# A change to a kernel

A Trainium2 kernel in Tile. Each change is traced through the code before it is run; then its result is given, and at the end why.

## The inputs

From the reference program:

~~~python
D_MODEL = 1024
BATCH = 1
SEQ = 512
DEPTH = 1
CHUNK = 64
EPS = 1e-6
HG_HEADS = 8
HG_DK = 128
HG_DV = D_MODEL // HG_HEADS
HG_WIDTH_K = HG_HEADS * HG_DK
HG_WIDTH_V = HG_HEADS * HG_DV
GDN_QK_HEADS = 8
GDN_V_HEADS = 16
GDN_DK = 128
GDN_DV = 128
GDN_WIDTH_K = GDN_QK_HEADS * GDN_DK
GDN_WIDTH_V = GDN_V_HEADS * GDN_DV
CONV_K = 4
D_FF = 2816
IN_SIZES = (HG_WIDTH_K, HG_WIDTH_K, HG_WIDTH_V, HG_WIDTH_V,
            GDN_WIDTH_K, GDN_WIDTH_K, GDN_WIDTH_V, GDN_V_HEADS, GDN_V_HEADS, GDN_WIDTH_V,
            D_MODEL, D_MODEL)
IN_WIDTH = sum(IN_SIZES)
kernel_name = "hgrn2_gdn_gated_macaron_block"
_drawn_inputs = setup_inputs
def setup_inputs(seed: int = 0) -> dict:
    key = jax.random.key(seed)
    ks = jax.random.split(key, 20)
    f32 = jnp.float32
    L = DEPTH
    def dense(k, shape):
        return jax.random.normal(k, shape, f32) * shape[-2] ** -0.5
    def gain(k, shape):
        return 1.0 + 0.05 * jax.random.normal(k, shape, f32)
    A = jax.random.uniform(ks[8], (L, GDN_V_HEADS), f32, 1.0, 16.0)
    dt = jnp.exp(jax.random.uniform(ks[9], (L, GDN_V_HEADS), f32, math.log(1e-3), math.log(1e-1)))
    dt_bias = dt + jnp.log(-jnp.expm1(-dt))
    return {
        "x": jax.random.normal(ks[0], (BATCH, SEQ, D_MODEL), f32),
        "ffn1_norm": gain(ks[1], (L, D_MODEL)),
        "ffn1_w_in": dense(ks[2], (L, D_MODEL, 2 * D_FF)),
        "ffn1_w_out": dense(ks[3], (L, D_FF, D_MODEL)),
        "mix_norm": gain(ks[4], (L, D_MODEL)),
        "w_in": dense(ks[5], (L, D_MODEL, IN_WIDTH)),
        "hgrn_lb_logits": 0.5 * jax.random.normal(ks[6], (L + 1, HG_WIDTH_K), f32),
        "hgrn_out_norm": gain(ks[7], (L, HG_DV)),
        "gdn_conv_w": 0.5 * jax.random.normal(ks[10], (L, CONV_K, 2 * GDN_WIDTH_K + GDN_WIDTH_V), f32),
        "gdn_a_log": jnp.log(A),
        "gdn_dt_bias": dt_bias,
        "gdn_out_norm": gain(ks[11], (L, GDN_DV)),
        "w_branch_hgrn": dense(ks[12], (L, HG_WIDTH_V, D_MODEL)),
        "w_branch_gdn": dense(ks[13], (L, GDN_WIDTH_V, D_MODEL)),
        "w_out": dense(ks[14], (L, D_MODEL, D_MODEL)),
        "ffn2_norm": gain(ks[15], (L, D_MODEL)),
        "ffn2_w_in": dense(ks[16], (L, D_MODEL, 2 * D_FF)),
        "ffn2_w_out": dense(ks[17], (L, D_FF, D_MODEL)),
        "final_norm": gain(ks[18], (D_MODEL,)),
    }
def setup_inputs(seed=0):
    import zlib
    import numpy as np
    out = dict(_drawn_inputs(seed))
    spreads = {}
    factors = {'hgrn_lb_logits': 3.155, 'hgrn_out_norm': 3.602, 'gdn_out_norm': 3.592, 'ffn2_norm': 3.122}
    for name, (base, spread) in spreads.items():
        noise = np.random.default_rng([zlib.crc32(name.encode()), seed]).standard_normal(out[name].shape)
        drawn = base * np.exp(spread * noise) if base else spread * noise
        out[name] = __import__('jax').numpy.asarray(drawn.astype(out[name].dtype))
    for name, factor in factors.items():
        out[name] = (out[name] * factor).astype(out[name].dtype)
    return out
~~~

## The kernel

This version passes the check below. Parts that the changes do not touch are left out, as marked.

~~~python
from contextlib import ExitStack, nullcontext
import numpy as np
import concourse.bass as bass
import concourse.tile as tile
from concourse import mybir
F32 = mybir.dt.float32
F32R = mybir.dt.float32r
I32 = mybir.dt.int32
AF = mybir.ActivationFunctionType
ALU = mybir.AluOpType
PSUM = bass.MemoryType.PSUM
DRAM = bass.MemoryType.DRAM
P = 128
T = 512
NT = T // P
D = 1024
KD = D // P
FF = 2816
KF = FF // P
EPS = 1e-6
HH = 8
QH = 8
VH = 16
C_F1, C_MX, C_F2, C_FN, C_HN, C_GN, C_LB, C_CV = 0, 8, 16, 24, 32, 33, 34, 50
C_N = C_CV + 32 * 4
LEVELS = (1, 2, 4, 8, 16)
DENSE = (
    "F0 Q0 F1 Q1 B0 F2 Q2 F3 Q3 B1 D0 F4 Q4 F5 Q5 B2 F6 Q6 F7 Q7 B3 "
    "k0 q0 k1 q1 y0 y1 y2 y3 v0 v1 y4 y5 y6 y7 k2 q2 v2 v3 z0 z1 k3 q3 v4 v5 z2 z3 k4 q4 v6 v7 z4 z5 "
# ... lines 30 to 37 stand in the diff
KEEP = 2
STAY = (15,)
CONVS = 7
SLACK = 0.8
LAG = dict(raw=3.5, gb=6.5, nb=6, m=7, out=5, back=6)
EASE = 2.5
LANES = {"a": 2, "b": 2, "d": 1, "e": 1}
class Desk:
    def __init__(self, **places):
        self.left, self.at, self.idle, self.now = dict(places), {}, {}, 0.0
        self.busy, self.asked, self.cur = [], [], None
    def start(self, rank, gen):
# ... lines 50 to 52 left out
    def fire(self, event):
        self.at[event] = self.cur.t
    def put(self, tag, n=1):
        self.left[tag] += n
    def resume(self, th):
        was, self.cur = self.cur, th
        th.want = next(th.gen, None)
        if th.want is not None:
# ... lines 61 to 63 left out
            elif th.want[0] == "use":
                self.busy.append(th)
            else:
                self.asked.append(th)
        self.cur = was
    def settle(self):
        again = True
        while again:
            again = False
            for th in sorted(self.asked, key=lambda th: th.rank):
                kind, *what = th.want
                if kind == "on" and all(e in self.at for e in what):
                    th.t = max([th.t] + [self.at[e] + 0.1 for e in what])
                elif kind == "get" and self.left[what[0]] >= what[1]:
                    self.left[what[0]] -= what[1]
# ... lines 79 to 85 left out
    def run(self):
        self.settle()
        while self.busy:
            ready = {}
            for th in self.busy:
                e = th.want[1]
                r = th.t + (SLACK if e == "PE" and th.rank[0] < 9 else 0)
                ready.setdefault(e, []).append((r, th))
            t, e = min((max(self.idle.get(e, 0.0), min(r for r, _ in w)), e) for e, w in ready.items())
            th = min((th for r, th in ready[e] if r <= t), key=lambda th: th.want[3:] or th.rank)
            self.now = t
            self.idle[e] = th.t = t + th.want[2]
            self.busy.remove(th)
            self.resume(th)
            self.settle()
        assert not self.asked, [(th.rank, th.want) for th in self.asked]
def body(tc, xT, cst, sqc, hmask, dta, w1o, w1a, w2a, wt, wn, wab, wbh, wbg, wo, w1b, w2b, yT, dbg=None):
    nc = tc.nc
    pe, act, dve, pool, sp = nc.tensor, nc.scalar, nc.vector, nc.gpsimd, nc.sync
    ctx = ExitStack()
    cp = ctx.enter_context(tc.tile_pool(name="cp", bufs=1))
    wp = ctx.enter_context(tc.tile_pool(name="wp", bufs=1))
    psd = ctx.enter_context(tc.tile_pool(name="psd", bufs=2, space=PSUM))
    psc = ctx.enter_context(tc.tile_pool(name="psc", bufs=1, space=PSUM))
    dr = ctx.enter_context(tc.tile_pool(name="dr", bufs=1, space=DRAM))
    cp.tile([P, 96], F32, name="edge")
    h = cp.tile([P, KD, T], F32, name="h")
    uh = cp.tile([P, KD, T], F32R, name="uh")
    ul = cp.tile([P, KD, T], F32R, name="ul")
    acc = cp.tile([P, T], F32, name="acc")
    rbc = cp.tile([P, T], F32, name="rbc")
    cs = cp.tile([P, 256], F32, name="cs")
    sq = cp.tile([P, 3, P], F32, name="sq")
    ident, tri, strict = sq[:, 0], sq[:, 1], sq[:, 2]
    hm = cp.tile([P, 5, 64], F32, name="hm")
    dtab = cp.tile([P, 32], F32, name="dtab")[:16, :2]
    ones = cp.tile([P, P], F32, name="ones")
    dve.memset(ones, 1.0)
    mhalf = cp.tile([P, 16], F32, name="mhalf")
    dve.memset(mhalf, -0.5)
    rcols = cp.tile([P, 16], F32, name="rcol")
    rcol, rhalf = rcols[:, 0:4], rcols[:, 8:12]
    def slab(src):
        f = src.shape[-1]
        lo = wp.tile([P, 512], F32R, tag="wlo", name="wlo", bufs=WB)
        hi = wp.tile([P, 512], F32R, tag="whi", name="whi", bufs=WB)
        raw = wp.tile([P, 512], F32, tag="raw", name="raw", bufs=RB)
        sp.dma_start(raw[:, :f], src)
        with tc.high_priority():
            act.copy(hi[:, :f], raw[:, :f])
            dve.tensor_tensor(lo[:, :f], raw[:, :f], hi[:, :f].bitcast(F32), op=ALU.subtract)
        return hi, lo
    def mm3(pt, ah, al, bh, bl, first, last):
        pe.matmul(pt, ah, bh, start=first, stop=False)
        pe.matmul(pt, ah, bl, start=False, stop=False)
        pe.matmul(pt, al, bh, start=False, stop=last)
    def dense(src, nk, xs, m=P, n=T, lane=None):
        if lane is None:
            pt = psd.tile([P, T], F32, tag="mm", name="pmm")
        else:
            pt = psc.tile([P, T], F32, tag="p" + lane, name="pmm", bufs=LANES[lane])
        k = 0
        while k < nk:
            w = min(512 // m, nk - k)
            hi, lo = slab(src[:, k * m:(k + w) * m])
            for i in range(w):
                a, b = xs(k + i)
                mm3(pt[:m, :n], hi[:, i * m:(i + 1) * m], lo[:, i * m:(i + 1) * m], a, b,
                    k + i == 0, k + i == nk - 1)
            k += w
        return pt
    def ux(k):
        return uh[:, k], ul[:, k]
    def prep(kt, c0):
        g = cs[:, c0 + kt:c0 + kt + 1]
# ... lines 161 to 167 stand in the diff
        s = pl.tile([P, T], F32, tag=tag, name="sqt", bufs=bufs)
        act.activation(s, h[:, kt], AF.Square)
# ... lines 170 to 230 stand in the diff
                sp.dma_start(spill[d], h[:, d])
            if c0 is not None:
                prep(d, c0)
# ... lines 234 to 321 stand in the diff
                              start=True, stop=True)
                act.copy(rbc[:, c], pb[:, :256])
# ... lines 324 to 345 stand in the diff
    pe, act, dve, pool, sp = nc.tensor, nc.scalar, nc.vector, nc.gpsimd, nc.sync
    cs, ident, tri, strict, hm, ones, mhalf = (e[k] for k in ("cs", "ident", "tri", "strict", "hm", "ones", "mhalf"))
    uh, ul, rbc, rcols, rcol, rhalf, h = (e[k] for k in ("uh", "ul", "rbc", "rcols", "rcol", "rhalf", "h"))
    psc, dr, dense, slab, wp, mm3, ux, hd, dbg = (
        e[k] for k in ("psc", "dr", "dense", "slab", "wp", "mm3", "ux", "hd", "dbg"))
    wt, wn, wab, wbh, wbg, wo, dta, psd = (e[k] for k in ("wt", "wn", "wab", "wbh", "wbg", "wo", "dtab", "psd"))
    def ps(name, lane="d"):
        return psc.tile([P, T], F32, tag="p" + lane, name=name, bufs=LANES[lane])
    def v3(ap, a):
        return ap.rearrange("p (a b) -> p a b", a=a)
    def bc(ap, n):
        return ap.unsqueeze(2).to_broadcast([ap.shape[0], ap.shape[1], n])
    def mid(ap, n):
        return ap.unsqueeze(1).to_broadcast([ap.shape[0], n, ap.shape[1]])
    def alloc(tag, bufs):
        def f(name, shape=(P, T), dt=F32):
            return mp.tile(list(shape), dt, tag=tag, name=name, bufs=bufs)
        return f
    op = [alloc(f"op{i}", 1) for i in range(8)]
    ta = alloc("ta", TA)
    tm = alloc("tm", 6)
    places = {}
    for size, names in ((1024, "n2:2 gz:2 fs:1 ut:1"), (512, "kn:3 gm:1 qm:2 gb:2 ln:1 at:4 vb:4 t64:2 on:2"),
# ... lines 369 to 374 left out
    lb0, lb1 = cs[:, C_LB:C_LB + 8], cs[:, C_LB + 8:C_LB + 16]
    lm = mp.tile([P, 8, 8], F32, name="lm")
    dve.tensor_tensor(lm[:, 0], lb0, lb1, op=ALU.max)
    dve.tensor_tensor(lm[:, 1], lb0, lm[:, 0], op=ALU.subtract)
    dve.tensor_tensor(lm[:, 2], lb1, lm[:, 0], op=ALU.subtract)
    act.activation(lm[:, 1:3], lm[:, 1:3], AF.Exp)
    dve.tensor_tensor(lm[:, 3], lm[:, 1], lm[:, 2], op=ALU.add)
    dve.reciprocal(lm[:, 3], lm[:, 3])
    cf = mp.tile([P, 8, 8], F32, name="cf")
# ... lines 384 to 386 left out
    dve.tensor_tensor(cf[:, 0], lm[:, 4], cf[:, 1], op=ALU.add)
# ... lines 388 to 491 left out
        dve.tensor_tensor(qs, pt, rbc, op=ALU.mult)
# ... lines 493 to 495 left out
        act.activation(th, qs, AF.Tanh, scale=0.5)
# ... lines 497 to 503 left out
    def h_f(i, pt):
# ... lines 505 to 507 left out
        fs = ta("fs")
        dve.tensor_tensor(fs, pt, rbc, op=ALU.mult)
        D.put("mm")
        yield A(512)
        act.activation(fs, fs, AF.Tanh, scale=0.5)
# ... lines 513 to 529 left out
    def h_head(i):
# ... lines 531 to 542 left out
        pd = [ps("pd", ln_), ps("pd2", ln_)]
# ... lines 544 to 549 left out
        at = place("on", "ah", (P, NT, P), 8)
# ... lines 551 to 574 left out
        fl, held = f, "at"
# ... lines 576 to 591 left out
                pl_ = ps("pl", ln_)
# ... lines 593 to 671 left out
        on = place(tag_o, "hon", (P, NT, P), 4)
# ... lines 673 to 682 left out
        dve.tensor_tensor(rho, rho, rcol, op=ALU.mult)
# ... lines 684 to 692 left out
        pt = ps("pt")
# ... lines 694 to 699 left out
        act.activation(oh, pt, AF.Copy, scale=gn)
        yield V(560)
        dve.scalar_tensor_tensor(ol, pt, gn, oh.bitcast(F32), op0=ALU.mult, op1=ALU.subtract)
# ... lines 703 to 726 left out
        act.activation(th, y, AF.Tanh, scale=0.5)
# ... lines 728 to 756 left out
        pt = ps("ptk", "e")
# ... lines 758 to 856 left out
        vb = G["vb"][u % 3 * 2 + i]
        yield T_(.5)
        pt = ps("ptv", "e")
# ... lines 860 to 886 left out
        lo, hi = slice(0, 64), slice(64, 128)
# ... lines 888 to 937 left out
        kq, kn, at, ut, sm = (st[k] for k in ("kq", "kn", "at", "ut", "sm"))
        vb = G["vb"][u % 3 * 2:u % 3 * 2 + 2]
# ... lines 940 to 983 left out
            pw = ps("pw", "b")
# ... lines 985 to 1071 left out
        dve.tensor_tensor(g, pt, rbc, op=ALU.mult)
        D.put("mm")
        yield A(512)
        act.activation(g, g, AF.Tanh, scale=0.5)
# ... lines 1076 to 1084 left out
        dve.tensor_tensor(o, pt, rbc, op=ALU.mult)
# ... lines 1086 to 1088 left out
        act.activation(g, o, AF.Tanh, scale=0.5)
# ... lines 1090 to 1100 left out
    def gate(key, g, t, o):
        yield "get", "thg", 1
        yield A(300)
        th = places["thg"]("thg", (P, 256))
        act.activation(th, o, AF.Tanh, scale=rhalf[:, t:t + 1])
        yield V(256)
        dve.scalar_tensor_tensor(g[:, t], th, 1.0, o, op0=ALU.add, op1=ALU.mult)
        D.put("thg")
        D.put("mm")
        if t == 3:
            D.fire(key)
    def operand(k, wait, get, make):
        yield "on", *wait
        if get:
            yield "get", get, 2
        yield "on", ("od", k), *([("so", k - 2)] if k > 10 else [])
        yield "get", "ta", 1
        yield S
        og = ta("og")
        sp.dma_start(og, od[k])
        yield "lag", LAG["back"]
        if k > 8:
            yield "on", "projected"
        yield *A(512), 1
        a, b = so[k] = make()
        act.copy(a, og)
        yield *V(512), 1
        dve.tensor_tensor(b, og, a.bitcast(F32), op=ALU.subtract)
        D.put("ta")
        D.fire(("so", k))
# ... lines 1131 to 1156 left out
        dve.scalar_tensor_tensor(g, g, 1.0, pts[d], op0=ALU.add, op1=ALU.mult)
# ... lines 1158 to 1182 left out
                    pts[d] = psd.tile([P, T], F32, tag="mm", name="pmm")
# ... lines 1184 to 1189 left out
    so, ms, pts = [None] * VH, [None] * 8, {}
    stay = dict.fromkeys(STAY)
    wbgs = [(d, q) for q in range(4) for d in (0, 1)] + [(d, q) for d in range(2, 8) for q in range(4)]
    G = {"kq": [hv[:, i].rearrange("p (c a b) -> p c a b", c=NT, a=2) for i in range(3)]}
    st = [{} for _ in range(8)]
    hq, hf, hv_, hg_ = {}, {}, {}, {}
    pl = lambda n, shape: places[n]("g" + n, shape)
    ex = lambda i, *shape: op[i](f"x{i}", shape)
    tb, big, col = (P, NT, P), (P, 2, NT, P), (P, 256)
    def claim(name, tag, n, shape, zero=False):
# ... lines 1200 to 1211 left out
    def second():
        yield "on", "decays"
        yield "use", "POOL", 1.0
        G["ut1"] = hv[:, 3].rearrange("p (s b) -> p s b", s=8)
        pool.memset(G["ut1"], 0.0)
        D.fire(("ut", 1))
# ... lines 1218 to 1236 left out
    todo = [(w[0], int(w[1:])) for w in DENSE.split()]
    gates = [("t", i) for i in range(16)]
    line, made, convs = [], {}, [x for x in todo if x[0] in "qkv"]
    def weights(k, i):
# ... lines 1241 to 1244 left out
        src = wbh[i] if k == "y" else wt[{"Q": 0, "F": 8, "q": 16, "k": 24, "v": 32, "t": 48, "z": 64}[k] + i]
# ... lines 1246 to 1262 left out
    def loader():
        n = 0
        while todo or gates:
# ... lines 1266 to 1273 left out
            for q, src in enumerate(weights(*x)):
# ... lines 1275 to 1277 left out
                raw = wp.tile([P, 512], F32, tag="raw", name="raw", bufs=RB)
# ... lines 1279 to 1281 left out
        for d, q in wbgs:
            yield "get", "raw", 1
            yield S
            raw = wp.tile([P, 512], F32, tag="raw", name="raw", bufs=RB)
# ... lines 1286 to 1291 left out
    def maker(key, raw):
        yield "lag", LAG["raw"]
        (k, i), q = key
        if k == "D":
            yield "get", "w", 1
            ab = [wp.tile([P, 512], F32R, tag=n, name=n, bufs=WB) for n in ("wlo", "whi")]
            for x, r in zip(ab, (raw[:, :256], raw[:, 256:])):
                hi, lo = (x.rearrange("p (k a b) -> p a k b", a=2, b=64)[:, a] for a in range(2))
# ... lines 1300 to 1308 left out
        if k == "B" and q in EXTRA[i]:
            yield "get", f"wx{q // 2}", 1
            yield A(512)
            hi, lo = extra(q // 2)
        else:
            yield "get", "w", 1
            yield A(512)
            lo = wp.tile([P, 512], F32R, tag="wlo", name="wlo", bufs=WB)
            hi = wp.tile([P, 512], F32R, tag="whi", name="whi", bufs=WB)
        act.copy(hi, raw)
        yield V(512)
        dve.tensor_tensor(lo, raw, hi.bitcast(F32), op=ALU.subtract)
# ... lines 1321 to 1324 left out
    def product():
        for n in range(len(todo) + len(gates) + len(line)):
# ... lines 1327 to 1340 left out
                            pt = psd.tile([P, T], F32, tag="mm", name="pnat")
# ... lines 1342 to 1354 left out
                        pt = psd.tile([P, T], F32, tag="mm", name="pmm")
# ... lines 1356 to 1363 left out
            for q in range(2):
                yield "on", ("slab", (x, q))
                hi, lo = made[x, q]
# ... lines 1367 to 1372 left out
                        pt = psd.tile([P, T], F32, tag="mm", name="pmm")
# ... lines 1374 to 1389 left out
    def norm():
        acc = e["acc"]
# ... lines 1392 to 1394 left out
        pt = ps("pst")
# ... lines 1396 to 1406 left out
        dve.tensor_scalar(rhalf, rcol, 0.5, None, op0=ALU.mult)
        yield "get", "d", 1
        yield T_(.9)
        pb = ps("pbc")
# ... lines 1411 to 1415 left out
        D.fire("rbc")
# ... lines 1417 to 1424 left out
    for name, tag, n, shape in (("kn", "kn", 3, tb), ("qm", "qm", 2, tb), ("n2", "n2", 2, big),
                                ("gz", "gz", 2, (P, NT, 256)), ("at", "at", 4, tb), ("vb", "vb", 4, tb),
                                ("m", "fs", 1, (P, 32, 32)), ("t0", "ft", 1, (P, 32, 8)), ("t12", "ln", 1, (P, 2, 32, 8)), ("x", "x", 1, col),
                                ("we", "we", 1, col), ("w", "w", 1, col)):
        D.start((6, 0), claim(name, tag, n, shape))
    D.start((6, 0), claim("ut", "ut", 1, (P, 8, P), True))
    D.start((6, 0), claim("t64", "t64", 2, (P, 4, 64), True))
    D.start((6, 0), second())
    D.start((6, 0), more())
# ... lines 1434 to 1440 left out
    homes = [([("E", 7)], "gb", two("gb", "gb")), ([("R", 4)], None, two("at", "at")),
             ([("N", 7)], None, two("gm", "qm")), ([("R", 5)], None, two("at", "at")), ([("I", 6)], None, one("n2")),
             ([("P", 7)], None, one("fs")), ([("K", 6)], None, one("ut")), ([("I", 7)], None, one("n2")),
             ([("I", 7)], None, two("t64", "t64"))]
    homes += [([], None, lambda i=i: (uh[:, i], ul[:, i])) for i in range(5)]
    for k, (wait, get, make) in enumerate(homes):
        D.start((7, k), operand(k, wait, get, make))
    for d in range(8):
        D.start((6, d, 1), merged(d))
    with tc.manual_schedule(engines={x.engine for x in (pe, act, dve, pool, sp)}):
        D.run()
    if dbg is not None and "og" in dbg:
        for i in range(16):
            sp.dma_start(dbg["og"][:, i], od[i])
    for d in range(8):
        hr = ta("hr")
# ... lines 1457 to 1463 stand in the diff
    k, n = w.shape
    return np.ascontiguousarray(w.reshape(k // P, P, n // P, P).transpose(2, 1, 0, 3)).reshape(n // P, P, k)
def _pairs(w):
    k, n = w.shape
    return np.ascontiguousarray(w.reshape(k // P, P, n // 256, 256).transpose(2, 1, 0, 3)).reshape(n // 256, P, 2 * k)
def layout(i):
    f = {k: np.asarray(v) for k, v in i.items()}
    x = f["x"].reshape(T, D)
    per = lambda v: v.reshape(-1, P).T
    conv = f["gdn_conv_w"][0]
    cst = np.concatenate([
# ... lines 1475 to 1477 left out
        conv.reshape(4, 32, P).transpose(2, 1, 0).reshape(P, 128)], axis=1)
    a = np.arange(P)
    sqc = np.stack([np.eye(P), a[:, None] <= a[None, :], a[None, :] < a[:, None]], 1)
    hmask = np.zeros((P, 9, 64))
    for l, hh in enumerate(LEVELS):
        g, b = np.divmod(np.arange(64), hh)
        hmask[:, l] = (a[:, None] >= 2 * hh * g) & (a[:, None] < 2 * hh * g + hh)
    eye4 = np.eye(32).reshape(32, 8, 4).transpose(2, 0, 1)
    hmask[:, 5:] = np.tile(np.repeat(eye4, 8, axis=0), (4, 1, 1)).reshape(P, 4, 64)
    w_in = f["w_in"][0]
    off = np.cumsum([0, 1024, 1024, 1024, 1024, 1024, 1024, 2048, 16, 16, 2048, 1024, 1024])
    part = [w_in[:, off[j]:off[j + 1]] for j in range(12)]
    wt = np.concatenate([_cols(part[j]) for j in (0, 1, 4, 5, 6, 10, 11, 9)])
    vg = np.stack([_pairs(part[j]).reshape(4, P, KD, 256) for j in (2, 3)], 3)
    wn = vg.reshape(4, P, 2, 2048).transpose(0, 2, 1, 3).reshape(8, P, 2048)
    wab = np.zeros((D, 64), np.float32)
    wab[:, 0:16] = part[7]
    wab[:, 32:48] = part[8]
    def ffn(n):
        wi, wo = f[f"ffn{n}_w_in"][0], f[f"ffn{n}_w_out"][0]
        c = _cols(wi)
        return np.stack([c[:KF], c[KF:]], 1), _cols(wo)
    w1a, w2a = ffn(1)
    w1b, w2b = ffn(2)
# ... lines 1502 to 1508 stand in the diff
    return {k: np.ascontiguousarray(v, dtype=np.float32) for k, v in out.items()}
def kernel(**inputs):
    import concourse.bacc as bacc
    from concourse.bass_utils import run_bass_kernel_spmd
    arrays = layout(inputs)
    nc = bacc.Bacc("TRN2", target_bir_lowering=False, num_devices=1, dynamic_dma_scratch_size=8192)
    args = [nc.dram_tensor(n, a.shape, F32, kind="ExternalInput").ap() for n, a in arrays.items()]
    args.append(nc.dram_tensor("yT", (P, KD, T), F32, kind="ExternalOutput").ap())
    with tile.TileContext(nc, schedule_with_timeline_sim=True) as tc:
        body(tc, *args)
    r = run_bass_kernel_spmd(nc, [arrays], core_ids=[0])
    y = r.results[0]["yT"]
    return np.ascontiguousarray(y.transpose(2, 1, 0)).reshape(1, T, D)
~~~

## The check

Each version is built for the chip and then run in the instruction-level simulator with its race detector on. The run must end, and the outputs must be finite and agree with the reference within bounds. A version can fail by a data race, a semaphore race, a deadlock, NaN or inf, wrong values, a read of memory that it has not written, or a refusal by the build. The simulator fills memory that was never written with NaN and refuses most reads of bytes that still belong to an earlier tile. Tile gives a tile its slot at its first write; tiles of one tag take their slots in the order in which the code first writes them, while other ready work may be reordered; a deadlock over slots is found when the kernel is built.

## Change 1, to the kernel above

~~~diff
--- before.py
+++ after.py
@@ -30,8 +30,9 @@
     "k5 q5 v8 v9 z6 z7 k6 q6 v10 v11 z8 z9 k7 q7 v12 v13 z10 z11 v14 v15 z12 z13 z14 z15 "
 )
 MERGE = (None, None, "a", "a", "b", "b", None, None)
-LATE = 1
 WB = 6
+RW, SW = 6, 4
+ORDER = [*range(4, 11), *range(12, 22), 0, 1, 2, 3, 11]
 EXTRA = ((1, 3, 5, 7), (1, 3, 5, 7), (1, 3, 5, 7), (5, 7))
 TA = 6
 RB = 3
@@ -161,7 +162,7 @@
         act.activation(uh[:, kt], h[:, kt], AF.Copy, scale=g)
         dve.scalar_tensor_tensor(ul[:, kt], h[:, kt], g, uh[:, kt].bitcast(F32),
                                  op0=ALU.mult, op1=ALU.subtract)
-    def sqacc(kt, pl, tag="sqt", bufs=2, add=pool):
+    def sqacc(kt, pl, tag="sw", bufs=SW, add=pool):
         if kt == 0:
             act.activation(acc, h[:, kt], AF.Square)
             return None
@@ -170,61 +171,271 @@
         if kt < KD - 1:
             add.tensor_tensor(acc, acc, s, op=ALU.add)
         return s
-    def stats(pl, last, between=lambda: None):
-        pt = psc.tile([P, T], F32, tag="pd", name="pst")
-        for i in range(NT):
-            c = slice(i * P, (i + 1) * P)
-            pe.matmul(pt[:, i:i + 1], acc[:, c], ones[:, :1], start=True, stop=False)
-            pe.matmul(pt[:, i:i + 1], last[:, c], ones[:, :1], start=False, stop=True)
-        root(pl, pt[:, :4], rcol)
-        between()
-        pb = psc.tile([P, T], F32, tag="pd", name="pbc")
-        for i in range(NT):
-            pe.matmul(pb[:, i * P:(i + 1) * P], rcol[:, i:i + 1].to_broadcast([P, P]), ident,
-                      start=True, stop=True)
-        act.copy(rbc, pb)
+    def stats(pl, last):
+        def sums():
+            pt = psc.tile([P, T], F32, tag="pd", name="pst")
+            for i in range(NT):
+                c = slice(i * P, (i + 1) * P)
+                pe.matmul(pt[:, i:i + 1], acc[:, c], ones[:, :1], start=True, stop=False)
+                pe.matmul(pt[:, i:i + 1], last[:, c], ones[:, :1], start=False, stop=True)
+            root(pl, pt[:, :4], rcol)
+        def spread():
+            pb = psc.tile([P, T], F32, tag="pd", name="pbc")
+            for i in range(NT):
+                pe.matmul(pb[:, i * P:(i + 1) * P], rcol[:, i:i + 1].to_broadcast([P, P]), ident,
+                          start=True, stop=True)
+            act.copy(rbc, pb)
+        return sums, spread
     def root(pl, ss, out):
         n = ss.shape[1]
         v = pl.tile([P, 4], F32, name="msq", bufs=1)
         dve.tensor_scalar(v[:, :n], ss, 1.0 / D, EPS, op0=ALU.mult, op1=ALU.add)
         pool.tensor_tensor(out, v[:, :n], mhalf[:, :n], op=ALU.pow)
-    def ffn(w1, w2, c0, after, late=0, lead=None, last=None):
-        with tc.tile_pool(name="ff", bufs=1) as fp:
-            gh = fp.tile([P, KF, T], F32R, name="gh")
-            gl = fp.tile([P, KF, T], F32R, name="gl")
-            early, ahead = [], []
+    class Raw:
+        def __init__(self, src, readers=1, fast=False):
+            self.src, self.left, self.fast = src, readers, fast
+    class Unit:
+        def __init__(self, raws, operand, run, comb=None, drop=()):
+            self.raws, self.operand, self.run, self.comb, self.drop = raws, operand, run, comb, drop
+    def plain(src, nk, xs, where, n=T):
+        held = {}
+        def unit(k):
+            w_ = min(4, nk - k)
+            raw = Raw(src[:, k * P:(k + w_) * P])
+            def run(hi, lo):
+                if k == 0:
+                    held["pt"] = where()
+                for i in range(w_):
+                    c = slice(i * P, (i + 1) * P)
+                    mm3(held["pt"][:, :n], hi[:, c], lo[:, c], *xs(k + i), k + i == 0, k + i == nk - 1)
+            return Unit([raw], lambda: raw.tile[:, :w_ * P], run, drop=(raw,))
+        return [unit(k) for k in range(0, nk, 4)], held
+    def stream(units, fp, early, hooks, posts):
+        waiting = [r for u in units for r in u.raws]
+        sent = {False: [], True: []}
+        todo = {n: 0 for n in ("comb", "cast", "low")}
+        parts = [None] * len(units)
+        def loads():
+            while waiting:
+                r = waiting[0]
+                n = sent[r.fast]
+                m = RW if r.fast else RB
+                if len(n) >= m and n[-m].left:
+                    break
+                r.tile = fp.tile([P, T], F32, name="rw", bufs=RW) if r.fast else \
+                    wp.tile([P, T], F32, tag="raw", name="raw", bufs=RB)
+                sp.dma_start(r.tile[:, :r.src.shape[-1]], r.src)
+                n.append(waiting.pop(0))
+        def ahead(comb, cast, low):
+            while todo["low"] < min(low, len(units)):
+                i = todo["low"]
+                x, hi, lo = parts[i]
+                dve.tensor_tensor(lo, x, hi.bitcast(F32), op=ALU.subtract)
+                for r in units[i].drop:
+                    r.left -= 1
+                todo["low"] += 1
+            loads()
+            while todo["comb"] < min(comb, len(units)):
+                if units[todo["comb"]].comb:
+                    units[todo["comb"]].comb()
+                    loads()
+                todo["comb"] += 1
+            while todo["cast"] < min(cast, len(units)):
+                i = todo["cast"]
+                x = units[i].operand()
+                f = x.shape[-1]
+                lo = wp.tile([P, 512], F32R, tag="wlo", name="wlo", bufs=WB)[:, :f]
+                hi = wp.tile([P, 512], F32R, tag="whi", name="whi", bufs=WB)[:, :f]
+                act.copy(hi, x)
+                parts[i] = x, hi, lo
+                todo["cast"] += 1
+            loads()
+        loads()
+        for i in range(early):
+            ahead(i + 1, i + 1, i)
+        ahead(early, early, early)
+        for t, u in enumerate(units):
+            for f in hooks.get(t, ()):
+                f()
+            u.run(*parts[t][1:])
+            for f in posts.get(t, ()):
+                f()
+            ahead(min(t, todo["cast"]) + WB + 3, min(t + WB + 1, todo["cast"] + 2), min(t + WB, todo["cast"]))
+        assert not waiting
+    def fast(w, p, xo, fp, at, posts, gate):
+        src = lambda n, q: w[ORDER[p], n][:, q * 512:(q + 1) * 512]
+        a11, a21, a22, a12 = (Raw(src(*x), r, True) for x, r in (((0, 0), 3), ((1, 0), 2), ((1, 1), 2), ((0, 1), 2)))
+        v, one = {}, (slice(0, 256), slice(256, 512))
+        def comb(n, x, y, op):
+            def f():
+                a, b = (z.tile if isinstance(z, Raw) else v[z] for z in (x, y))
+                v[n] = fp.tile([P, T], F32, name="sw", bufs=SW)
+                pool.tensor_tensor(v[n], a, b, op=op)
+                for z in (x, y):
+                    if isinstance(z, Raw):
+                        z.left -= 1
+            return f
+        def prod(o, c, new=None):
+            def run(hi, lo):
+                if new:
+                    v["pt"] = psc.tile([P, T], F32, tag="p" + new, name="px", bufs=LANES[new]) if new != "m" else \
+                        psd.tile([P, T], F32, tag="mm", name="px")
+                for i in range(4):
+                    k = slice(i * P, (i + 1) * P)
+                    mm3(v["pt"][:, one[c]], hi[:, k], lo[:, k], xo[o][0][:, i], xo[o][1][:, i], i == 0, i == 3)
+            return run
+        def sums(n, add, twice=False):
+            t, pt = fp.tile([P, T], F32, name=n, bufs=2 if n == "fa" else 1), v["pt"]
+            t2, p2, add = (x.rearrange("p (a t) -> p a t", t=256) for x in (t, pt, add))
+            dve.tensor_tensor(t2, p2, add.to_broadcast([P, 2, 256]) if twice else add, op=ALU.add)
+            return t
+        def f0():
+            v["p1"] = fp.tile([P, 256], F32, name="p1", bufs=2)
+            act.copy(v["p1"], v["pt"][:, one[0]])
+        def f2():
+            v["ua"] = sums("fa", v["p1"], True)
+        def f3():
+            act.activation(v["ua"][:, one[1]], v["ua"][:, one[1]], AF.Silu)
+        def f4():
+            v["uu"] = sums("uu", v["ua"][:, one[0]], True)
+            v["vb"] = fp.tile([P, 256], F32, name="vb", bufs=2)
+            dve.tensor_tensor(v["vb"], v["pt"][:, one[1]], v["uu"][:, one[0]], op=ALU.add)
+        def f6():
+            v["uc"] = sums("uc", v["uu"])
+        def f7():
+            act.activation(v["uc"][:, one[1]], v["uc"][:, one[1]], AF.Silu)
+        def f8():
+            ua, uc = v["ua"], v["uc"]
+            gate(p, (ua[:, one[1]], uc[:, one[1]]), (uc[:, one[0]], v["vb"]))
+        for t, f in ((0, f0), (2, f2), (3, f3), (4, f4), (6, f6), (7, f7), (8, f8)):
+            posts.setdefault(at + t, []).append(f)
+        raw = lambda x: lambda: x.tile
+        of = lambda n: lambda: v[n]
+        s1, s2 = comb("s1", a21, a22, ALU.add), comb("s2", "s1", a11, ALU.subtract)
+        return [
+            Unit([a11, a21], raw(a11), prod(0, 0, "m"), drop=(a11,)),
+            Unit([a22, a12], of("s2"), prod(2, 0, "a"), lambda: (s1(), s2())),
+            Unit([], raw(a12), prod(3, 1), drop=(a12,)),
+            Unit([], of("s1"), prod(1, 1, "b")),
+            Unit([], of("s3"), prod(4, 0), comb("s3", a11, a21, ALU.subtract)),
+            Unit([], of("s4"), prod(5, 1, "m"), comb("s4", a12, "s2", ALU.subtract)),
+            Unit([], raw(a22), prod(6, 0), drop=(a22,))]
+    def operands(c0, xs, rooms, steps, posts):
+        xn = rooms["a"]
+        t1, t2 = (rooms["b"][:, 5 + 2 * i:7 + 2 * i].rearrange("p a (b t) -> p (a b) t", t=256) for i in range(2))
+        xo = [[xs[:, 4 * o + 2 * i:4 * o + 2 * i + 2].rearrange("p a (b t) -> p (a b) t", t=256) for i in range(2)]
+              for o in range(7)]
+        b11, b12 = xn[:, :4, :256], xn[:, :4, 256:]
+        b21, b22 = xn[:, 4:, :256], xn[:, 4:, 256:]
+        what = {0: b11, 1: t1, 2: t2, 3: b21, 4: t1, 5: b22, 6: t2}
+        high = lambda o: lambda: act.copy(xo[o][0], what[o])
+        low = lambda o: lambda: dve.tensor_tensor(xo[o][1], what[o], xo[o][0].bitcast(F32), op=ALU.subtract)
+        less = lambda eng, t, x, y: lambda: eng.tensor_tensor(t, x, y, op=ALU.subtract)
+        scaled = lambda k: lambda: dve.scalar_tensor_tensor(xn[:, k], h[:, k], cs[:, c0 + k:c0 + k + 1], rbc,
+                                                            op0=ALU.mult, op1=ALU.mult)
+        work = ((scaled(0), scaled(1)), (scaled(2), scaled(3), less(pool, t1, b12, b11), high(0)),
+                (low(0), scaled(4)), (scaled(5), scaled(6), scaled(7)), (less(dve, t2, b22, t1), high(2), high(3)),
+                (low(2), low(3), high(1)), (low(1), less(pool, t1, b22, b12), less(pool, t2, b21, t2), high(4)),
+                (low(4), high(5)), (low(5), high(6)), (low(6),))
+        for t, fs in zip(steps, work):
+            posts.setdefault(t, []).extend(fs)
+        return xo
+    def ffn(w1, w2, c0, after, slow, lead=None, last=None):
+        with tc.tile_pool(name="ff", bufs=1) as fp, \
+                tc.manual_schedule(engines={x.engine for x in (pe, act, dve, pool, sp)}):
+            room = lambda n, m, dt=F32: fp.tile([P, m, T], dt, tag="room" + n, name="room" + n)
+            rooms = dict(a=room("a", 8), b=room("b", 9))
+            xs = fp.tile([P, 28, T], F32R, name="xs")
+            units, posts, hooks = [], {}, {}
+            on = lambda t, f: posts.setdefault(t, []).append(f)
+            mm = lambda: psd.tile([P, T], F32, tag="mm", name="pmm")
+            pa = lambda: psc.tile([P, T], F32, tag="pa", name="pmm", bufs=LANES["a"])
+            def gate(p, a, b):
+                g = rooms["b"][:, p] if p < 9 else rooms["a"][:, p - 9] if p < 17 else \
+                    fp.tile([P, T], F32, name="g", bufs=1)
+                for x, y, c in zip(a, b, (slice(0, T),) if len(a) == 1 else (slice(0, 256), slice(256, 512))):
+                    dve.tensor_tensor(g[:, c], x, y, op=ALU.mult)
+                if p >= 17:
+                    hi, lo = uh[:, 24 - p], ul[:, 24 - p]
+                    act.copy(hi, g)
+                    dve.tensor_tensor(lo, g, hi.bitcast(F32), op=ALU.subtract)
+            def scale(pt, n, t=None):
+                t = fp.tile([P, T], F32, name=n, bufs=2 if n == "fa" else 1) if t is None else t
+                dve.tensor_tensor(t, pt, rbc, op=ALU.mult)
+                return t
+            def columns(p, pts):
+                v = {}
+                def first():
+                    v["a"] = scale(pts[0](), "fa")
+                def second():
+                    b = scale(pts[1](), "uc")
+                    act.activation(v["a"], v["a"], AF.Silu)
+                    gate(p, (v["a"],), (b,))
+                return first, second
+            done = 0
             if lead is not None:
-                early, ahead = opening(w1, fp)
-            for j in range(len(early) // 2, late):
-                for n in ("fa", "fb"):
-                    early.append(fp.tile([P, T], F32, name=n, bufs=3))
-                    act.copy(early[-1], dense(w1[j, len(early) % 2 ^ 1], KD, ux))
-            if lead is not None:
+                pts, s = opening(fp)
                 lead()
-            for j in range(KF):
-                if j < late:
-                    pa, pb = a, b = early[2 * j:2 * j + 2]
-                    if lead is not None and j:
-                        a, b = (fp.tile([P, T], F32, name=n, bufs=3) for n in ("fa", "fb"))
-                    dve.tensor_tensor(a, pa, rbc, op=ALU.mult)
-                    dve.tensor_tensor(b, pb, rbc, op=ALU.mult)
-                else:
-                    pa = ahead.pop(0) if ahead else dense(w1[j, 0], KD, ux)
-                    a = fp.tile([P, T], F32, name="fa", bufs=3)
-                    dve.tensor_tensor(a, pa, rbc, op=ALU.mult)
-                    pb = ahead.pop(0) if ahead else dense(w1[j, 1], KD, ux)
-                    b = fp.tile([P, T], F32, name="fb", bufs=3)
-                    dve.tensor_tensor(b, pb, rbc, op=ALU.mult)
-                act.activation(a, a, AF.Silu)
-                dve.tensor_tensor(a, a, b, op=ALU.mult)
-                act.copy(gh[:, j], a)
-                dve.tensor_tensor(gl[:, j], a, gh[:, j].bitcast(F32), op=ALU.subtract)
+                sums, spread = stats(fp, s)
+                hooks[0], hooks[1] = [sums], [spread]
+                for p in range(2):
+                    first, second = columns(p, [lambda x=x: x for x in pts[2 * p:2 * p + 2]])
+                    on(p + 1, first)
+                    on(p + 1, second)
+                done, start = 2, 2
+            else:
+                sums, spread = stats(fp, rbc)
+                hooks[1], hooks[2] = [sums], [spread]
+                start = 3
+            for p in range(done, slow):
+                us = []
+                for n in range(2):
+                    x, held = plain(w1[ORDER[p], n], KD, ux, pa if lead is None and p == 0 else mm)
+                    units += x
+                    us.append((len(units) - 1, held))
+                f = columns(p, [lambda x=x: x["pt"] for _, x in us])
+                for (t, _), g in zip(us, f):
+                    on(max(t, start - 1), g)
+            xo = operands(c0, xs, rooms, [*range(start, start + 10)], posts)
+            for p in range(slow, KF):
+                units += fast(w1, p, xo, fp, len(units), posts, gate)
+            end = len(units)
+            go, moved = [None] * KF, [None] * KF
+            freed = [xs[:, k] for o in (0, 2, 3, 1, 4, 5, 6) for k in range(4 * o, 4 * o + 4)]
+            def part(p):
+                def f():
+                    if p == 9:
+                        rb = room("b", 9, F32R)
+                        freed.extend(rb[:, k] for k in range(9))
+                    hi, lo = freed.pop(0), freed.pop(0)
+                    g = rooms["b"][:, p] if p < 9 else rooms["a"][:, p - 9]
+                    act.copy(hi, g)
+                    dve.tensor_tensor(lo, g, hi.bitcast(F32), op=ALU.subtract)
+                    go[ORDER[p]] = moved[ORDER[p]] = hi, lo
+                return f
+            for p in range(17):
+                on(end - 6 + p if p < 6 else end + (p - 6) // 3, part(p))
+            for p in range(17, KF):
+                go[ORDER[p]] = moved[ORDER[p]] = uh[:, 24 - p], ul[:, 24 - p]
+            def move():
+                ra = room("a", 8, F32R)
+                freed.extend(ra[:, k] for k in range(8))
+                for p in range(17, KF):
+                    moved[ORDER[p]] = freed.pop(0), freed.pop(0)
+                    for x, y in zip(moved[ORDER[p]], go[ORDER[p]]):
+                        pool.tensor_copy(x, y.bitcast(F32))
             for d in range(KD if last is None else KD - 1):
-                pt = dense(w2[d], KF, lambda k: (gh[:, k], gl[:, k]))
-                dve.scalar_tensor_tensor(h[:, d], pt, 0.5, h[:, d], op0=ALU.mult, op1=ALU.add)
-                after(d, fp)
+                x, held = plain(w2[d], KF, lambda k, d=d: go[k] if d < 2 else moved[k], mm)
+                units += x
+                def close(d=d, held=held):
+                    dve.scalar_tensor_tensor(h[:, d], held["pt"], 0.5, h[:, d], op0=ALU.mult, op1=ALU.add)
+                    after(d, fp)
+                on(len(units) - 1, close)
+                if d == 0 and last is None:
+                    on(len(units) - 1, move)
             if last is not None:
-                last(gh, gl, fp)
+                last(go, fp, units, on)
+            stream(units, fp, 3, hooks, posts)
     def nextnorm(c0, spill=None, defer=False, **sqt):
         def after(d, pl):
             if spill is not None:
@@ -234,88 +445,73 @@
             if defer and d == KD - 1:
                 act.activation(rbc, h[:, d], AF.Square)
                 return
-            s = sqacc(d, pl, **sqt)
-            if d == KD - 1:
-                stats(pl, s)
+            sqacc(d, pl, **sqt)
         return after
-    def opening(w, pl):
-        with tc.manual_schedule(engines={x.engine for x in (pe, act, dve, pool, sp)}):
-            raws = {}
-            def fetch(eng, kt, c=slice(0, 512)):
-                if kt not in raws:
-                    raws[kt] = wp.tile([P, 512], F32, tag="raw", name="raw", bufs=RB)
-                eng.dma_start(raws[kt][:, c], w1o[kt, :, c])
-            act.dma_start(cs[:, :C_N], cst)
-            fetch(act, 0, slice(0, 256))
-            act.activation(rbc[:, :1], ones[:, :1], AF.Silu)
-            sp.dma_start(h[:, 0], xT[:, 0])
-            fetch(sp, 0, slice(256, 512))
-            for kt in range(1, KD):
-                sp.dma_start(h[:, kt], xT[:, kt])
-                fetch(sp, kt)
-                if kt == 4:
-                    sp.dma_start(sq, sqc)
-            pw = psc.tile([P, T], F32, tag="pe", name="pwarm", bufs=LANES["e"])
-            for i in range(11):
-                pe.matmul(pw[:, :P], ones, ones, start=True, stop=True)
-            pts = [psd.tile([P, T], F32, tag="mm", name="pmm") for _ in range(2)]
-            pts += [psc.tile([P, T], F32, tag="pa", name="pmm", bufs=LANES["a"]) for _ in range(2)]
-            for kt in range(KD):
-                prep(kt, C_F1)
-                lo = wp.tile([P, 512], F32R, tag="wlo", name="wlo", bufs=WB)
-                hi = wp.tile([P, 512], F32R, tag="whi", name="whi", bufs=WB)
-                for c in (slice(0, 256), slice(256, 512)) if kt == 0 else (slice(0, 512),):
-                    act.copy(hi[:, c], raws[kt][:, c])
-                    dve.tensor_tensor(lo[:, c], raws[kt][:, c], hi[:, c].bitcast(F32), op=ALU.subtract)
-                for o, pt in enumerate(pts):
-                    c = slice(o * P, (o + 1) * P)
-                    mm3(pt, hi[:, c], lo[:, c], uh[:, kt], ul[:, kt], kt == 0, kt == KD - 1)
-                if kt:
-                    sqacc(kt - 1, pl, add=dve)
-            s = sqacc(KD - 1, pl)
-            slabs = [slab(w[2, 0][:, :512])]
-            out = []
-            for pt, n in zip(pts, ("fa", "fb")):
-                out.append(pl.tile([P, T], F32, name=n, bufs=3))
-                act.copy(out[-1], pt)
-            slabs.append(slab(w[2, 0][:, 512:]))
-            more = []
-            def half(n):
-                if n % 2 == 0:
-                    more.append(psd.tile([P, T], F32, tag="mm", name="pmm"))
-                for i in range(4):
-                    k, c = n % 2 * 4 + i, slice(i * P, (i + 1) * P)
-                    mm3(more[-1], *(x[:, c] for x in slabs[n]), *ux(k), k == 0, k == KD - 1)
-            def between():
-                half(0)
-                slabs.append(slab(w[2, 1][:, :512]))
-            stats(pl, s, between)
-            half(1)
-            slabs.append(slab(w[2, 1][:, 512:]))
-            half(2)
-            half(3)
-        return out + pts[2:], more
+    def opening(pl):
+        raws = {}
+        def fetch(eng, kt, c=slice(0, 512)):
+            if kt not in raws:
+                raws[kt] = wp.tile([P, 512], F32, tag="raw", name="raw", bufs=RB)
+            eng.dma_start(raws[kt][:, c], w1o[kt, :, c])
+        act.dma_start(cs[:, :C_N], cst)
+        fetch(act, 0, slice(0, 256))
+        act.activation(rbc[:, :1], ones[:, :1], AF.Silu)
+        sp.dma_start(h[:, 0], xT[:, 0])
+        fetch(sp, 0, slice(256, 512))
+        for kt in range(1, KD):
+            sp.dma_start(h[:, kt], xT[:, kt])
+            fetch(sp, kt)
+            if kt == 4:
+                sp.dma_start(sq, sqc)
+        pw = psc.tile([P, T], F32, tag="pe", name="pwarm", bufs=LANES["e"])
+        for i in range(11):
+            pe.matmul(pw[:, :P], ones, ones, start=True, stop=True)
+        pts = [psd.tile([P, T], F32, tag="mm", name="pmm") for _ in range(2)]
+        pts += [psc.tile([P, T], F32, tag="pa", name="pmm", bufs=LANES["a"]) for _ in range(2)]
+        for kt in range(KD):
+            prep(kt, C_F1)
+            lo = wp.tile([P, 512], F32R, tag="wlo", name="wlo", bufs=WB)
+            hi = wp.tile([P, 512], F32R, tag="whi", name="whi", bufs=WB)
+            for c in (slice(0, 256), slice(256, 512)) if kt == 0 else (slice(0, 512),):
+                act.copy(hi[:, c], raws[kt][:, c])
+                dve.tensor_tensor(lo[:, c], raws[kt][:, c], hi[:, c].bitcast(F32), op=ALU.subtract)
+            for o, pt in enumerate(pts):
+                c = slice(o * P, (o + 1) * P)
+                mm3(pt, hi[:, c], lo[:, c], uh[:, kt], ul[:, kt], kt == 0, kt == KD - 1)
+            if kt:
+                sqacc(kt - 1, pl, add=dve)
+        s = sqacc(KD - 1, pl)
+        out = []
+        for pt, n in zip(pts, ("fa", "uc")):
+            out.append(pl.tile([P, T], F32, name=n, bufs=2 if n == "fa" else 1))
+            act.copy(out[-1], pt)
+        return out + pts[2:], s
     def lead():
         sp.dma_start(hm, hmask[:, 0:5])
         sp.dma_start(dtab, dta)
-    def last(gh, gl, pl):
+    def last(go, pl, units, on):
         scaled = (1, 3, 5)
-        with tc.tile_pool(name="fo", bufs=1) as fo:
+        def ahead():
             for kt in scaled:
                 act.activation(h[:, kt], h[:, kt], AF.Copy, scale=cs[:, C_FN + kt:C_FN + kt + 1])
-            for q in range(2):
-                c = slice(q * 256, q * 256 + 256)
-                pt = dense(w2b[KD - 1], KF, lambda k: (gh[:, k, c], gl[:, k, c]), n=256)
-                dve.scalar_tensor_tensor(h[:, KD - 1, c], pt[:, :256], 0.5, h[:, KD - 1, c], op0=ALU.mult, op1=ALU.add)
-                s = fo.tile([P, 256], F32, name="s7", bufs=2)
+        on(len(units), ahead)
+        for q in range(2):
+            c = slice(q * 256, q * 256 + 256)
+            x, held = plain(w2b[KD - 1], KF, lambda k, c=c: [x[:, c] for x in go[k]],
+                            lambda: psd.tile([P, T], F32, tag="mm", name="pmm"), 256)
+            units += x
+            def close(q=q, c=c, held=held):
+                dve.scalar_tensor_tensor(h[:, KD - 1, c], held["pt"][:, :256], 0.5, h[:, KD - 1, c],
+                                         op0=ALU.mult, op1=ALU.add)
+                s = pl.tile([P, 256], F32, name="p1", bufs=2)
                 act.activation(s, h[:, KD - 1, c], AF.Square)
                 ps_ = psc.tile([P, T], F32, tag="pd", name="pst")
                 for i in range(2):
                     pe.matmul(ps_[:, i:i + 1], acc[:, (2 * q + i) * P:(2 * q + i + 1) * P], ones[:, :1],
                               start=True, stop=False)
                     pe.matmul(ps_[:, i:i + 1], s[:, i * P:(i + 1) * P], ones[:, :1], start=False, stop=True)
-                r = fo.tile([P, 2], F32, name="rl", bufs=2)
-                root(fo, ps_[:, :2], r)
+                r = pl.tile([P, 16], F32, name="rl", bufs=2)[:, :2]
+                root(pl, ps_[:, :2], r)
                 pb = psc.tile([P, T], F32, tag="pe", name="pbc")
                 for i in range(2):
                     pe.matmul(pb[:, i * P:(i + 1) * P], r[:, i:i + 1].to_broadcast([P, P]), ident,
@@ -324,22 +520,23 @@
                 for kt in range(KD):
                     g = cs[:, C_FN + kt:C_FN + kt + 1]
                     if kt % 2 == 0:
-                        o = fo.tile([P, 2, 256], F32, name="yo", bufs=4)
+                        o = pl.tile([P, T], F32, name="rw", bufs=RW).rearrange("p (a t) -> p a t", a=2)
                     if kt in scaled:
                         pool.tensor_tensor(o[:, 1], h[:, kt, c], rbc[:, c], op=ALU.mult)
                     else:
                         dve.scalar_tensor_tensor(o[:, kt % 2], h[:, kt, c], g, pb[:, :256], op0=ALU.mult, op1=ALU.mult)
                     if kt % 2 == 1:
                         sp.dma_start(yT[:, kt - 1:kt + 1, c], o)
+            on(len(units) - 1, close)
     hd = dr.tile([KD, P, T], F32, name="hd")
-    ffn(w1a, w2a, C_F1, nextnorm(C_MX, hd, defer=True), late=2, lead=lead)
+    ffn(w1a, w2a, C_F1, nextnorm(C_MX, hd, defer=True), 4, lead=lead)
     if dbg is not None and "h1" in dbg:
         sp.dma_start(dbg["h1"], h)
     with tc.tile_pool(name="mp", bufs=1) as mp:
         mixer(tc, mp, locals())
     if dbg is not None and "h2" in dbg:
         sp.dma_start(dbg["h2"], h)
-    ffn(w1b, w2b, C_F2, nextnorm(None), late=LATE, last=last)
+    ffn(w1b, w2b, C_F2, nextnorm(None), 3, last=last)
     ctx.close()
 def mixer(tc, mp, e):
     nc = tc.nc
@@ -1457,7 +1654,7 @@
         sp.dma_start(hr, hd[d])
         pt = dense(wo[d], KD, lambda k: ms[k])
         dve.scalar_tensor_tensor(h[:, d], pt, 0.5, hr, op0=ALU.mult, op1=ALU.add)
-        e["nextnorm"](C_F2, tag="ta", bufs=TA)(d, mp)
+        e["nextnorm"](C_F2, defer=True, tag="ta", bufs=TA)(d, mp)
 def _kpn(w):
     return w.reshape(-1, P, w.shape[1]).transpose(1, 0, 2)
 def _cols(w):
@@ -1502,7 +1699,7 @@
     out = dict(
         xT=_kpn(x.T), cst=cst, sqc=sqc, hmask=hmask,
         dta=np.stack([f["gdn_dt_bias"][0], f["gdn_a_log"][0]], 1),
-        w1o=w1a[:2].reshape(4, P, KD, P).transpose(2, 1, 0, 3).reshape(KD, P, 512),
+        w1o=w1a[ORDER[0]:ORDER[0] + 2].reshape(4, P, KD, P).transpose(2, 1, 0, 3).reshape(KD, P, 512),
         w1a=w1a, w2a=w2a, wt=wt, wn=wn, wab=_kpn(wab).reshape(P, -1),
         wbh=_cols(f["w_branch_hgrn"][0]), wbg=_cols(f["w_branch_gdn"][0]), wo=_cols(f["w_out"][0]),
         w1b=w1b, w2b=w2b)
~~~

### Trace

1. The diff, hunk by hunk.
 - Constants: `LATE` goes. `RW, SW = 6, 4` and a permutation `ORDER` of the 22 FF blocks come in.
 - `sqacc` now uses tag "sw" with 4 slots.
 - `stats` returns two closures, `sums` and `spread`, on PSUM tag "pd".
 - New `Raw`, `Unit`, `plain`, `stream`: weight slabs through "raw" (3 slots), "rw" (6), "wlo"/"whi" (6 each).
 - New `fast`: seven half-size products per block, tiles "sw", "p1", "fa", "uu", "uc", "vb", banks "mm", "pa", "pb".
 - New `operands`: 28 columns of `xs` plus scratch in rooms "a" and "b".
 - `ffn` is rebuilt with `columns`, `scale`, `gate`, `part`, `move`.
 - `opening` loses its lookahead and renames its copies to "fa"/"uc".
 - `last` becomes units; its output tiles use tag "rw".
 - The mixer's last norm is deferred; `w1o` follows `ORDER`.

2. Is the seven-product algebra right? A11, A12 are the gate's K halves, A21, A22 the up projection's. `s1`=A21+A22, `s2`=s1-A11, `s3`=A11-A21, `s4`=A12-s2. `t1`=b12-b11, `t2`=b22-t1, then `t1`=b22-b12 and `t2`=b21-t2, the usual fourth operand negated.
 - `ua` holds P1+P6 and P1+P2, so its second half is C11 and receives Silu in `f3`.
 - `uu` holds U3 and U4; `vb`=P5+U3=C22.
 - `uc` holds U3 plus the negated P4, which is C21, and U4+P3=C12.
 - `gate` multiplies (C11, C12) by (C21, C22). The algebra closes.

3. Do two accumulation groups in one bank disturb each other? Unit 1 finishes half 0 with `i == 3` before unit 2 starts half 1. The Trainium skill's PSUM page says a first matmul clears bits over the bank, not data, and the first group adds nothing afterwards. `f0` reads only the written half of its bank. No loss here.

4. Can `stream` read a raw slab that was not loaded? Steady state after unit t: low = t+6, cast = t+7, comb = t+9. With a block at `at`, its successor's `comb` at at+8 runs at t = at and needs a11', a21', a22', the last being the sixth load after a11. a11's readers are its drop, s2 at at+1 and s3 at at+4, all emitted by t = at-4.
 The start in the first FFN: blocks 2 and 3 give 8 plain units, 0 to 7. At t=0 low is 3 and cast becomes 5; at t=1 low is 5, so raws 5, 6, 7 become loadable, and unit 9's `comb` finds its slabs. The second FFN has 12 plain units; at t=4 low is 10, which releases raw 11. The slots suffice.

5. Do "wlo"/"whi" slots wrap too early? The highest cast index after unit t is t+6, reusing unit t's slot, whose matmuls have been emitted. The subtraction for lo reaches t+5. That holds.

6. Reader counts: a11 has 3 (drop, s2, s3), a21 has 2 (s1, s3), a22 has 2 (s1, drop), a12 has 2 (drop, s4). They match `Raw(src(*x), r, True)`.

7. Now the carried blocks of the first FFN. `opening` ends with:
 `for pt, n in zip(pts, ("fa", "uc")):`
 `out.append(pl.tile([P, T], F32, name=n, bufs=2 if n == "fa" else 1))`
 `act.copy(out[-1], pt)`
 `pl` is `fp`. So `pts[0]` is an "fa" tile (slot 0 of 2) and `pts[1]` is a "uc" tile in the only "uc" slot.

8. Block p=0: `columns(p, [lambda x=x: x for x in pts[2 * p:2 * p + 2]])` receives those two tiles. At t=1 `first` runs `scale(pts[0](), "fa")`: a new "fa" tile takes slot 1 and reads slot 0. That is fine, and `rbc` was written by `spread` in `hooks[1]` just before.
 Then `second` runs `b = scale(pts[1](), "uc")`. With `t=None`, `scale` executes `fp.tile([P, T], F32, name=n, bufs=2 if n == "fa" else 1)`, a fresh "uc" tile with bufs=1, then `dve.tensor_tensor(t, pt, rbc, op=ALU.mult)`, where `pt` is the old "uc" tile.

9. Does that instruction get its slot? The new tile needs the single "uc" slot at this first write. The slot is released only after every accessor of the old tile, and this very multiply is an accessor of the old tile. It would have to complete before it may start.
 Could the two be the same tile? No: each call to `tile()` makes a new one, and nothing passes `t`. Could the tags differ? Both use the name "uc" in the same pool, the same sharing by name on which "fa", "uu" and "rw" depend. Before the change, the j=0 block multiplied in place (`pa, pb = a, b = early[...]`) and other copies went into tags with 3 slots; that arrangement is gone. The wait is circular.

10. Remaining places.
 - Block p=1 takes PSUM sources from "pa", so it has no such self-overlap; `uc` is then read by `gate` before the next one.
 - `part(0)` at t=end-6 overwrites xs columns 0 and 1, last read by unit end-7; `part(2)` at end-4 overwrites operand 2, read at end-6. Both come after their readers.
 - `freed`: 28+9 = 37 entries, 34 used by 17 parts, 3+8 = 11 remain for 10 moved tiles.
 - `w1o` uses blocks 4 and 5, matching `ORDER[0]` and `ORDER[1]`.
 - The second FFN's statistics read `rbc` as the last square, written by the deferred branch, before `spread` overwrites it.

11. Weighing: the arithmetic, reader counts and slab order hold. The "uc" self-overlap in step 8 lies on the straight path of the first FFN and does not depend on timing, because no reordering can separate one instruction's read from its own write. The forecast is that slot allocation finds a cycle while the kernel is being built, so a deadlock comes before any value is computed.

Verdict before the run: it deadlocks (chance of passing: 6 in 100).

### Result

The version deadlocked.

~~~text
DeadlockException: Deadlock detected!
Tile raw_393 (needed by I-394, InstDMACopy from kernel.py::227) is waiting for a slot of tag 'raw' (without tag= or offset=, a tile's tag is its name) of pool 'wp' (bufs=3); all of that tag's slots are held by raw_320, raw_326, raw_332.
Tile uc_385 (needed by I-386, InstTensorTensor from kernel.py::364) is waiting for a slot of tag 'uc' (without tag= or offset=, a tile's tag is its name) of pool 'ff' (bufs=1); all of that tag's slots are held by uc_306.
If the tiles on a line above must be live at the same time, raise bufs= for their tag or give some of them another tag.
  line 1714, in kernel: with tile.TileContext(nc, schedule_with_timeline_sim=True) as tc:
~~~

## Trying a fix

Steps 7 to 9 found this fault: `uc_306` is the carried copy in `opening`, `uc_385` the output of its own multiply I-386. `raw_393` only follows: its slots await subtractions queued on the Vector engine behind I-386. The carried copy needs another slot, and "uu" is idle until `f4`.

~~~diff
--- before.py
+++ after.py
@@ -483,5 +483,5 @@
         s = sqacc(KD - 1, pl)
         out = []
-        for pt, n in zip(pts, ("fa", "uc")):
+        for pt, n in zip(pts, ("fa", "uu")):
             out.append(pl.tile([P, T], F32, name=n, bufs=2 if n == "fa" else 1))
             act.copy(out[-1], pt)
~~~

The multiply now reads the "uu" slot and writes the free "uc" slot, so it can finish and the raw slabs drain. "uu" already has one slot of the same shape in this pool, so no space is added, and `f4` first writes it long after block 0. The two "fa" slots also suffice. The remaining risk is a fault in the large rewrite, in values, space or a race, that the early deadlock hid. Chance of passing: 84 in 100.

The patched version passed the check.

The pass bears out that the carried copy in the only "uc" slot was the fault; a second "uc" slot or a multiply in place would also break this cycle. The stalled raw load went with that one edit. It settles the build and the check's values and races for these inputs only; the patched version was not run on a chip. The patch cures the fault, gives up no part of the change, and takes no new slot. `scale(pts[0](), "fa")` has the same shape but two slots, so nothing else needs mending.

## Why change 1 failed

The deciding rule is Tile's, and the message bears it out: a tile gets its slot at its first write, and the slot is released only after every accessor of the earlier tile. An instruction that reads one tile of a single-slot tag cannot be the first writer of the next. Before the change, block j=0 of this FFN multiplied in place and the "fa" and "fb" tags had three slots each.

On a chip. The build stops while the instructions are being ordered, so no program exists and nothing reaches a chip.

The trace in hindsight. Step 9 decided it, from the facts in steps 7 and 8.

Step 4 is false in two counts. It says "raws 5, 6, 7 become loadable" at t=1. Raw 5 needs only raw 2 dropped, done when the early pass brings low to 3, so t=1 frees raws 6 and 7. It also says "at t=4 low is 10, which releases raw 11". Raw 11 needs raw 8 dropped, so low 9, reached at t=3. In both places the step dates the release too late; the slots still suffice.

The patched version's pass bears out the reader counts, the product algebra and the freed columns for this check.

To carry over. When a change puts temporaries on one tag with `bufs=N`, check whether the instruction that first writes a new tile also reads the tile whose slot it needs, which is the previous one where N is 1. Such an instruction waits on itself. Writing into the old tile in place avoids it, and so does a slot that is free.
